# A change to a kernel

A Trainium2 kernel in raw Bass. Each change is traced through the code before it is run; then its result is given, and at the end why.

## The inputs

From the reference program:

~~~python
D_MODEL = 1024
BATCH = 1
SEQ = 256
DEPTH = 2
HEAD_DIM = 64
SB_HEADS = 4
NSA_HEADS = 8
NSA_GROUPS = 2
NSA_HPG = NSA_HEADS // NSA_GROUPS
NSA_BRANCHES = 3
MLA_HEADS = 4
MLA_NOPE = 64
MLA_ROPE = 32
MLA_V = 64
MLA_QK = MLA_NOPE + MLA_ROPE
MLA_Q_LORA = 256
MLA_KV_LORA = 128
ROPE_THETA = 10000.0
Q_BLOCK = 128
CMP_LEN = 32
CMP_STRIDE = 16
CMP_HIDDEN = 256
SEL_BLOCK = 64
SEL_TOPK = 16
N_LOCAL_BLOCKS = 2
WINDOW = 512
NUM_BUCKETS = 32
MAX_DISTANCE = 1024
N_MIXERS = 3
D_FF = 2816
N_EXPERTS = 8
TOP_K = 2
EXPERT_FF = 3584
N_DENSE_LAYERS = (DEPTH + 1) // 2
N_MOE_LAYERS = DEPTH // 2
EPS = 1e-6
NEG_INF = -1e30
FORCE = 1e30
SB_W = SB_HEADS * HEAD_DIM
NSA_QW = NSA_HEADS * HEAD_DIM
NSA_KVW = NSA_GROUPS * HEAD_DIM
IN_SPLITS = (SB_W, SB_W, SB_W,
             NSA_QW, NSA_KVW, NSA_KVW, NSA_KVW, NSA_KVW, NSA_KVW, NSA_KVW, NSA_HEADS * NSA_BRANCHES,
             MLA_Q_LORA, MLA_KV_LORA, MLA_ROPE,
             N_MIXERS * D_MODEL)
IN_COLS = sum(IN_SPLITS)
~~~

The reference program's inputs, by name, type and shape:

~~~text
x: float32 [1, 256, 1024]
rel_bias_table: float32 [32, 8]
mix_norm: float32 [2, 1024]
w_in: float32 [2, 1024, 5560]
b_gate: float32 [2, 3072]
sb_w_o: float32 [2, 256, 1024]
nsa_q_norm: float32 [2, 64]
nsa_k_norm: float32 [2, 3, 64]
nsa_cmp_pos: float32 [2, 2, 32, 64]
nsa_cmp_w1: float32 [2, 2, 2048, 256]
nsa_cmp_w2: float32 [2, 2, 256, 64]
nsa_w_o: float32 [2, 512, 1024]
mla_q_a_norm: float32 [2, 256]
mla_kv_a_norm: float32 [2, 128]
mla_w_uq: float32 [2, 256, 384]
mla_w_ukv: float32 [2, 128, 512]
mla_q_norm: float32 [2, 96]
mla_k_norm: float32 [2, 96]
mla_w_o: float32 [2, 256, 1024]
w_out: float32 [2, 1024, 1024]
ffn_norm: float32 [2, 1024]
dense_w_gate: float32 [1, 1024, 2816]
dense_w_up: float32 [1, 1024, 2816]
dense_w_down: float32 [1, 2816, 1024]
moe_router: float32 [1, 1024, 8]
moe_w_gate: float32 [1, 8, 1024, 3584]
moe_w_up: float32 [1, 8, 1024, 3584]
moe_w_down: float32 [1, 8, 3584, 1024]
~~~

## The kernel

This version passes the check below. Parts that the changes do not touch are left out, as marked.

~~~python
from contextlib import ExitStack
import concourse.bass as bass
from concourse import mybir
ALU = mybir.AluOpType
ACT = mybir.ActivationFunctionType
F32 = mybir.dt.float32
F32R = mybir.dt.float32r
U32 = mybir.dt.uint32
I32 = mybir.dt.int32
AX = mybir.AxisListType
P = 128
SEQ, D = 256, 1024
NT = SEQ // P
KD = D // P
DEPTH = 2
HD = 64
EPS = 1e-6
NEG = -1e30
SBQ, SBK, SBV = 0, 256, 512
NQ, KC, VC, KS, VS, KW, VW, NG = 768, 1280, 1408, 1536, 1664, 1792, 1920, 2048
CQ, CKV, KR, GATES = 2072, 2328, 2456, 2488
# ... lines 22 to 27 stand in the diff
FF_DENSE, FF_EXPERT, N_EXPERTS = 2816, 3584, 8
EXPERT_UNITS = FF_EXPERT // 512
DENSE_GROUPS = [(f, min(512, FF_DENSE - f)) for f in range(0, FF_DENSE, 512)]
SLOT = 4096
RING = 4
MOE_RING = 6
JOBS = ([("mla", i, hp) for i in range(NT) for hp in range(2)]
        + [(kind, i, r) for i in range(NT) for r in range(4) for kind in ("sel", "win")])
FIRST_SPARSE = {i: JOBS.index(("sel", i, 0)) for i in range(NT)}
# ... lines 37 to 82 stand in the diff
        seq += [("gate", u), ("down", u - 1), ("up", u)]
    return seq + [("down", units - 1)]
DENSE_CHUNKS = ffn_chunks(len(DENSE_GROUPS))
# ... lines 86 to 91 left out
SPLIT_BUFS = 3
PASSES_OF_RING = PAIR * len(EXPERT_CHUNKS) // MOE_RING
assert PASSES_OF_RING * MOE_RING == PAIR * len(EXPERT_CHUNKS) and DENSE_HALVES % SPLIT_BUFS == 0 and EXPERT_HALVES % SPLIT_BUFS == 0
# ... lines 95 to 106 stand in the diff
        def sem(name):
            return ctx.enter_context(nc.semaphore(name))
        ps = ctx.enter_context(nc.psum_tensor("ps", [P, 8, 512], F32))
        PROJ0 = RING * SLOT
# ... lines 111 to 114 left out
        PROBST0 = MT0 + 2048
        PCT0 = PROBST0 + 1024
        arena_at = -(-nc.sbuf_base // 32) * 32
        arena = sb("arena", [P, PCT0 + 1024])
        proj = arena[:, PROJ0:BIAS0].rearrange("p (t n) -> p t n", t=NT)
        bias = arena[:, BIAS0:TMP0].rearrange("p (h k) -> p h k", h=8)
        tmp = arena[:, TMP0:CMP0]
# ... lines 122 to 125 left out
        pcT = arena[:, PCT0:].rearrange("p (h q) -> p h q", h=8)
        def rounded(name, shape, at):
            return nc.alloc_sbuf_tensor_at(name, shape, F32R, offset=arena_at + 4 * at)
        w_hi = [rounded(f"w_hi{b}", [P, SLOT // 2], PROJ0 + b * (SLOT // 2)) for b in range(2)]
        w_lo = [rounded(f"w_lo{b}", [P, SLOT // 2], PROJ0 + SLOT + b * (SLOT // 2)) for b in range(2)]
        h_hi = rounded("h_hi", [P, KD, SEQ], PROJ0 + 2 * SLOT)
        h_lo = rounded("h_lo", [P, KD, SEQ], MT0)
# ... lines 133 to 142 left out
        hT = sb("hT", [P, KD, SEQ])
# ... lines 144 to 146 left out
        mqk = heads[:, 0:NT * 8 * MQ].rearrange("p (t h d) -> p t h d", t=NT, h=8)
        mv = heads[:, NT * 8 * MQ:].rearrange("p (t h d) -> p t h d", t=NT, h=4)
        probs = mqk[:, :, :, :].rearrange("p t h d -> p (t h d)").rearrange("p (b n) -> p b n", b=3)
        pcs = cmp_x[:, 0, 0:2, :].rearrange("p g (h n) -> p g h n", h=8)
        yT_at = -(-nc.sbuf_base // 32) * 32
# ... lines 152 to 166 stand in the diff
        trig = sb("trig", [P, 2, NT, 16])
        bgate = sb("bgate", [12, 512])
        router = sb("router", [P, KD, N_EXPERTS])
        table = sb("table", [64, 8])
# ... lines 171 to 189 left out
        NS = 2 * N_EXPERTS + 1
        xTf = xT[:, :, :].rearrange("p a b -> p (a b)")
        slots, comb = (xTf[:, o:o + NT * NS].rearrange("p (t e) -> p t e", t=NT) for o in (0, 64))
# ... lines 193 to 208 left out
        stick_tmp = tmp.rearrange("p (h k) -> p h k", h=4)
        rvec = tmp[0:8, 0:512]
        onehot = tmp[0:33, 512:1024]
        bias_dram = nc.dram_tensor("bias_by_distance", (8, 512), F32, kind="Internal").ap()
# ... lines 213 to 218 stand in the diff
        bias_out, bias_in = sem("bias_out"), sem("bias_in")
        v_done, a_done, g_done = sem("vector_done"), sem("scalar_done"), sem("gpsimd_done")
        setup_pe, setup_dve = sem("setup_pe"), sem("setup_dve")
        sq_ready, sums_ready, rstd_ready, xn_ready = sem("sq_ready"), sem("sums_ready"), sem("rstd_ready"), sem("xn_ready")
        head_sq, head_sums, head_rstd, heads_normed = sem("head_sq"), sem("head_sums"), sem("head_rstd"), sem("heads_normed")
        cmp_x_ready = sem("cmp_x_ready")
        mla_in, mla_rope_in, mla_sq, mla_sums, mla_rstd, mla_ready = (
            sem("mla_in"), sem("mla_rope_in"), sem("mla_sq"), sem("mla_sums"), sem("mla_rstd"), sem("mla_ready"))
        ng_exp = sem("ng_exp")
        stick_out = sem("stick_out")
        keys_split = sem("keys_split")
        ch_ready, ch_exp, ch_act = sem("ch_ready"), sem("ch_exp"), sem("ch_act")
        ck_sums, ck_rstd, ck_ready = sem("ck_sums"), sem("ck_rstd"), sem("ck_ready")
        stick_z, stick_ln, stick_sp, stick_t, stick_w = (
            sem("stick_z"), sem("stick_ln"), sem("stick_sp"), sem("stick_t"), sem("stick_w"))
        cmp_s, cmp_e, cmp_p = sem("cmp_s"), sem("cmp_e"), sem("cmp_p")
# ... lines 235 to 240 stand in the diff
        act_turned, a_hi_ready, a_lo_ready = sem("act_turned"), sem("a_hi_ready"), sem("a_lo_ready")
        x_dense = sem("x_dense")
        route_pe, route_dve, route_exp, routed = sem("route_pe"), sem("route_dve"), sem("route_exp"), sem("routed")
        now_ready, pick_ready = sem("now_ready"), sem("pick_ready")
        gathered, gains_applied, e_hi_ready, e_lo_ready = sem("gathered"), sem("gains_applied"), sem("e_hi_ready"), sem("e_lo_ready")
        put_turned, putT_ready = sem("put_turned"), sem("putT_ready")
        ye_ready, ye_copied, spread, added = sem("ye_ready"), sem("ye_copied"), sem("spread"), sem("added")
        x_final, out_done = sem("x_final"), sem("out_done")
        def bank(key):
            return uses[key][0]
        def bank_taken_over(pe, key):
            b, n = uses[key]
            if n > 0:
                pe.wait_ge(bank_free[b], n)
        def bank_written(eng, key):
            b, n = uses[key]
            eng.wait_ge(bank_full[b], n + 1)
        def bank_read(eng, key):
            b, n = uses[key]
            eng.wait_ge(bank_free[b], n + 1)
        def slot_of(key):
# ... lines 262 to 278 stand in the diff
            return arena[:, s * SLOT:s * SLOT + k * w].rearrange("p (k w) -> p k w", k=k)
        block = ctx.enter_context(nc.Block())
        @block.sync
        def _(sp):
            def rows(ap):
# ... lines 284 to 290 stand in the diff
                elif kind == "wo":
                    bank_written(sp, (L, "y", NT - 1, 1, 2))
                elif kind == "wout":
                    bank_written(sp, (L, "out", NT - 1, 1))
                else:
                    sp.wait_ge(lo_ready, 2 * DENSE_CHUNKS.index((kind, key[2])) + 2)
            sp.dma_start(x[:, :, :], a["x"][0].rearrange("(t p) d -> p t d", p=P)).then_inc(x_in, 16)
# ... lines 298 to 307 stand in the diff
                    parts = [(slot_view(s, KD, w), rows(a["w_in"][L, :, c0:c0 + w]))]
                elif kind == "small":
                    v = slot_view(s, 1, 1536)[:, 0, :]
                    parts = [(v[:, 0:768].rearrange("p (k w) -> p k w", k=2), rows(a["mla_w_uq"][L])),
# ... lines 312 to 330 left out
                for dst, src in parts:
                    sp.dma_start(dst, src).then_inc(full, 16)
            def expert_loads(pair, first_expert, first=False):
                for o in range(PAIR):
                    for m, (kind, u) in enumerate(EXPERT_CHUNKS):
                        n = o * len(EXPERT_CHUNKS) + m
                        if not first or n >= MOE_RING:
                            sp.wait_ge(lo_ready, pair * (PAIR * EXPERT_HALVES) + (DENSE_HALVES + 2 * (n - MOE_RING + 1)))
# ... lines 339 to 346 left out
                        if kind == "down":
                            src = a["moe_w_down"][0, one, 512 * u:512 * u + 512, :]
                        else:
                            src = a["moe_w_" + kind][0, one, :, 512 * u:512 * u + 512]
                        sp.dma_start(expert_slot(n, *chunk_shape(kind, 512)),
                                     src.rearrange("e (k p) n -> p (e k) n", p=P)).then_inc(slot_full[slot_order[n % MOE_RING]], 16)
# ... lines 353 to 355 left out
            sp.wait_ge(routed, 2)
# ... lines 357 to 360 left out
            sp.wait_ge(x_final, 1)
            sp.dma_start(out[0].rearrange("(t p) d -> p t d", p=P), x[:, :, :]).then_inc(out_done, 16)
            sp.wait_ge(out_done, 16)
        @block.gpsimd
        def _(pool):
            g = [0]
            def link(ins):
                g[0] += 1
                ins.then_inc(g_done, 1)
                pool.wait_ge(g_done, g[0])
            link(nc.gpsimd.memset(gain_rows, 0.0))
            link(nc.gpsimd.memset(table[32:64, :], NEG))
# ... lines 373 to 380 stand in the diff
                                         base=0, pattern=[[-1, P]], channel_multiplier=1))
            link(nc.gpsimd.memset(stick_mask[:, :], 0.0))
            for c in (0, 256):
                link(nc.gpsimd.affine_select(out=stick_mask[:, c:c + P], in_=stick_mask[:, c:c + P],
                                             compare_op=ALU.is_ge, fill=NEG, base=-1, pattern=[[1, P]],
# ... lines 386 to 398 left out
            def inverse_norm(s, n, done):
                link(nc.gpsimd.tensor_scalar(s, s, 1.0 / n, EPS, ALU.mult, ALU.add))
                w = s.shape[-1]
                nc.gpsimd.tensor_tensor(s, s, mhalf[0:s.shape[0], 0:w], ALU.pow).then_inc(done, 1)
# ... lines 403 to 426 left out
        def _(act_e):
            c = [0]
            def link(ins):
                c[0] += 1
                ins.then_inc(a_done, 1)
                act_e.wait_ge(a_done, c[0])
            act = nc.scalar.activation
# ... lines 434 to 457 stand in the diff
                        act_e.wait_ge(x_in, 16)
                    elif N % 2:
                        bank_read(act_e, (N // 2, "out", t, 0))
                        bank_read(act_e, (N // 2, "out", t, 1))
                    else:
# ... lines 463 to 473 stand in the diff
                read_out(key, proj[:, t, c0:c0 + w], ps[:, bank(key), 0:w])
# ... lines 475 to 489 stand in the diff
                for t in range(NT):
                    key = (L, "xt", t, 0)
                    read_out(key, xT[:, 0:4, P * t:P * t + P], ps[:, bank(key), :].rearrange("p (j q) -> p j q", j=4))
                projection_out(L, 6, 0)
                for t in range(NT):
# ... lines 495 to 499 left out
                    nc.scalar.copy(mqk[:, t, 4:8, 0:HD], both[:, :, 0:HD]).then_inc(mla_in, 1)
                    nc.scalar.copy(mv[:, t, :, :], both[:, :, HD:P]).then_inc(bank_free[bank(key)], 1)
                for t in range(NT):
                    act_e.wait_ge(mla_in, NT * L + t + 1)
                    bank_read(act_e, (L, "uq", t))
                    act_e.wait_ge(mla_rope_in, L + 1)
                    act_e.wait_ge(*((head_sums, NT * L + NT) if t == 0 else (mla_sums, NT * L + 1)))
                    act(tmp[:, 0:768], mqk[:, t, :, :].rearrange("p h d -> p (h d)"), ACT.Square).then_inc(mla_sq, 1)
# ... lines 508 to 518 left out
                act(tmp, tmp, ACT.Ln, bias=1.0).then_inc(stick_ln, 1)
# ... lines 520 to 529 left out
                for hp in range(2):
                    key = (L, "sbo", hp)
                    act_e.wait_ge(stick_out, 2 * L + hp + 1)
                    nc.scalar.copy(yT[:, hp, :], ps[:, bank(key), 0:SEQ]).then_inc(bank_free[bank(key)], 1)
# ... lines 534 to 582 left out
            def ffn_rounded_parts(chunks, q0, n0, tiles, widths, landed, slot, gate_bank, turn_bank, extra=None):
# ... lines 584 to 590 left out
                for m, (kind, u) in enumerate(chunks):
                    rows, cols = chunk_shape(kind, widths[u])
                    src = slot(m, rows, cols).rearrange("p k w -> p (k w)")
# ... lines 594 to 623 left out
            def put_out(it):
                act_e.wait_ge(put_turned, it + 1)
                nc.scalar.copy(putT, ps[:, 1, 0:SEQ]).then_inc(putT_ready, 1)
            def gathered_rounded(it):
                for h in range(2):
                    act_e.wait_ge(gains_applied, it * 2 + (h + 1))
                    nc.scalar.copy(e_hi[:, 4 * h:4 * h + 4, :], gathered_f[h].rearrange("p (j s) -> p j s", j=4)).then_inc(e_hi_ready, 1)
            gathered_rounded(0)
            act_e.sem_inc(ye_ready, 1)
            def expert(pair, o):
# ... lines 634 to 643 left out
                nc.scalar.copy(ye[:, 0:512], ps[:, 4, :]).then_inc(ye_ready, 1)
# ... lines 645 to 654 left out
        def _(dve):
            c = [0]
            V = nc.vector
            def link(ins):
                c[0] += 1
                ins.then_inc(v_done, 1)
                dve.wait_ge(v_done, c[0])
# ... lines 662 to 668 left out
            def residual_norm(L, which, col):
                N = 2 * L + (which == "norm2")
                for t in range(NT):
# ... lines 672 to 678 stand in the diff
            def projection_out(L, c_, t):
                c0, w = CHUNKS[c_]
# ... lines 681 to 691 stand in the diff
                V.tensor_reduce(sums[:, t, 0:18], tmp[:, 0:1152].rearrange("p (h d) -> p h d", d=HD), AX.X, ALU.add)
                V.tensor_reduce(sums[:, t, 18:19], tmp[:, 1152:1408], AX.X, ALU.add)
                V.tensor_reduce(sums[:, t, 19:20], tmp[:, 1408:1536], AX.X, ALU.add).then_inc(head_sums, 1)
                dve.wait_ge(head_rstd, NT * L + t + 1)
                q = proj[:, t, NQ:NQ + 512].rearrange("p (g r d) -> p g r d", g=2, r=4)
                pairs = xn[:, t, 0:512].rearrange("p (r g d) -> p g r d", r=4, g=2)
                for g in range(2):
                    V.tensor_tensor(pairs[:, g], q[:, g], bc(sums[:, t, 4 * g:4 * g + 4], HD), ALU.mult)
                for c0, n, s0 in ((KS, 2, 12), (KW, 2, 16)):
                    v = proj[:, t, c0:c0 + n * HD].rearrange("p (h d) -> p h d", d=HD)
                    V.tensor_tensor(v, v, bc(sums[:, t, s0:s0 + n], HD), ALU.mult)
                V.tensor_scalar(proj[:, t, CQ:CQ + 256], proj[:, t, CQ:CQ + 256], sums[:, t, 18:19], None, ALU.mult)
                V.tensor_scalar(proj[:, t, CKV:CKV + P], proj[:, t, CKV:CKV + P], sums[:, t, 19:20], None,
                                ALU.mult).then_inc(heads_normed, 1)
            def turned_mixer_inputs(L, t):
# ... lines 707 to 710 left out
                V.tensor_scalar(xT[:, 4:8, q], ps[:, bank(key), :].rearrange("p (j q) -> p j q", j=4),
                                gains[:, g0 + G_Q:g0 + G_Q + 1], None, ALU.mult).then_inc(bank_free[bank(key)], 1)
# ... lines 713 to 715 left out
                for kv in range(2):
                    for g in range(2):
                        for par in range(2):
                            src = b[64 * g:64 * g + 64, (2 + kv) * P:(3 + kv) * P].rearrange("p (m j) -> p m j", j=2)
# ... lines 720 to 725 left out
            def latent_heads(L, t):
# ... lines 727 to 743 left out
                link(V.tensor_tensor(r[:, 3], x1, sin, ALU.mult))
                V.tensor_tensor(x1, r[:, 0], r[:, 1], ALU.subtract)
                V.tensor_tensor(x2, r[:, 2], r[:, 3], ALU.add).then_inc(mla_ready, 1)
# ... lines 747 to 760 stand in the diff
                link(V.reciprocal(flat, flat))
                projection_out(L, 5, 1)
# ... lines 763 to 768 stand in the diff
                    bank_read(dve, (L, "uq", t))
                    bank_read(dve, (L, "ukv", t))
# ... lines 771 to 794 left out
                V.tensor_copy(ckv_c[0:N_CMP, :, :], ps[0:N_CMP, bank(key), 0:4 * HD].rearrange("p (f d) -> p f d", f=4)).then_inc(bank_free[bank(key)], 1)
# ... lines 796 to 811 left out
                for h in range(4):
                    key = (L, "S", h)
                    bank_written(dve, key)
                    V.tensor_tensor(stick[:, h, :], stick[:, h, :], ps[:, bank(key), 0:384],
                                    ALU.subtract).then_inc(bank_free[bank(key)], 1)
# ... lines 817 to 819 left out
                if L == 0:
                    for h in range(8):
                        key = (0, "flip", h)
                        bank_written(dve, key)
                        V.tensor_copy(bias[:, h, :], ps[:, bank(key), 0:384]).then_inc(bank_free[bank(key)], 1)
# ... lines 825 to 853 left out
                for t in range(NT):
                    dve.wait_ge(gates_ready, NT * L + t + 1)
                    for h in range(2):
                        to = xn[:, t, 512 * h:512 * h + 512]
                        for m in range(3):
                            key = (L, "y", t, h, m)
                            gate = proj[:, t, GATES + D * m + 512 * h:GATES + D * m + 512 * h + 512]
# ... lines 861 to 917 left out
            def ffn_remainders(chunks, q0, n0, tiles, widths, slot, up_bank, turn_bank, extra=None):
# ... lines 919 to 933 left out
                for m, (kind, u) in enumerate(chunks):
                    rows, cols = chunk_shape(kind, widths[u])
                    src = slot(m, rows, cols).rearrange("p k w -> p (k w)")
# ... lines 937 to 1005 left out
            def pick_tokens(it, first=False):
# ... lines 1007 to 1010 left out
                V.tensor_copy(now[:, 2:4], comb[:, :, bass.ds(it, 1)].rearrange("p t o -> p (t o)")).then_inc(now_ready, 1)
# ... lines 1012 to 1017 left out
            def gathered_out(it):
# ... lines 1019 to 1023 left out
                for h in range(2):
                    dve.wait_ge(e_hi_ready, it * 2 + (h + 1))
                    V.tensor_tensor(e_lo[:, 4 * h:4 * h + 4, :], gathered_f[h].rearrange("p (j s) -> p j s", j=4),
                                    e_hi[:, 4 * h:4 * h + 4, :].bitcast(F32), ALU.subtract).then_inc(e_lo_ready, 1)
# ... lines 1028 to 1058 left out
        @block.tensor
        def _(pe):
            mm, turn = nc.tensor.matmul, nc.tensor.transpose
# ... lines 1062 to 1071 stand in the diff
                    ins = turn(ps[:, bank(key), P * j:P * j + P], xn[:, t, P * (4 * h + j):P * (4 * h + j + 1)], ident[:, :])
                done(ins, key)
            def turned_norm(L, which):
# ... lines 1075 to 1078 left out
                        turn_residual((L, which, t, h), t, h)
            def project(L, c, t):
                c0, w = CHUNKS[c]
# ... lines 1082 to 1099 stand in the diff
                pairs = [xn[:, t, P * r:P * r + P] for r in range(4)]
                sources = [[p[:, c0:c0 + P] for c0 in (SBQ, SBQ + P, SBK, SBK + P)], pairs,
                           [p[:, c0:c0 + P] for c0 in (KS, KW, KC, VC)],
# ... lines 1103 to 1109 left out
            def latent_up(L, t):
                small = slot_view(slot_of((L, "small")), 1, 1536)[:, 0, :]
# ... lines 1112 to 1122 left out
            def compress_hidden(L):
# ... lines 1124 to 1127 left out
                for kv in range(2):
                    weights_landed(pe, (L, "w1", kv))
                    w1 = slot_view(slot_of((L, "w1", kv)), 16, 256)
# ... lines 1131 to 1142 left out
            def compress_out(L):
                key = (L, "c2")
                small = slot_view(slot_of((L, "small")), 1, 1536)[:, 0, :]
# ... lines 1146 to 1155 left out
            def job_scores(L, j):
# ... lines 1157 to 1160 left out
                for h in range(2):
# ... lines 1162 to 1164 left out
                    else:
                        row = (8 if kind == "sel" else 9) + 2 * h
# ... lines 1167 to 1186 left out
            def job_value(L, j):
# ... lines 1188 to 1196 left out
                for h in range(2):
# ... lines 1198 to 1206 left out
                                 stop=(kind == "mla" and kc == i))
                    if kind == "win":
                        ins = mm(o, ckv_c[0:N_CMP, 2 + h, :], pcT[0:N_CMP, 4 * h + r, :], start=False, stop=True)
# ... lines 1210 to 1222 stand in the diff
                for t in range(NT):
                    bank_read(pe, (L, "xt", t, 0))
                for h in range(4):
# ... lines 1226 to 1250 left out
                for h in range(4):
# ... lines 1252 to 1256 left out
                    done(mm(b[:, SEQ:SEQ + P], tri_ge[:, :], stick_tmp[:, h, SEQ:SEQ + P], start=True, stop=True), key)
                if L == 0:
                    pe.wait_ge(bias_in, 16)
# ... lines 1260 to 1266 stand in the diff
                    key = (L, "sc", i)
                    bank_taken_over(pe, key)
                    for h in range(8):
# ... lines 1270 to 1304 left out
                wo = [slot_view(slot_of((L, "wo", k)), 4, D) for k in range(2)]
# ... lines 1306 to 1320 left out
                wout = [slot_view(slot_of((L, "wout", k)), 4, D) for k in range(2)]
# ... lines 1322 to 1332 left out
            def ffn(chunks, q0, n0, tiles, widths, hi, lo, gate_bank, up_bank, turn_bank, y_bank, before_last=None,
                    before_last_down=None, y_free=None, extra=None):
                T = len(tiles)
                def products(q, kind, u, half):
                    rows, cols = chunk_shape(kind, widths[u])
                    rows //= 2
                    wh, wl = (v[q % SPLIT_BUFS][:, 0:rows * cols].rearrange("p (k w) -> p k w", k=rows) for v in (w_hi, w_lo))
                    first = half == 0 and (kind != "down" or u == 0)
                    last = half == 1 and (kind != "down" or u == len(widths) - 1)
# ... lines 1342 to 1462 left out
def shape_constants():
# ... lines 1464 to 1469 left out
    onehot = np.zeros((33, 512), np.float32)
# ... lines 1471 to 1475 left out
    trig = np.stack([np.cos(ang), np.sin(ang)]).astype(np.float32)
    return onehot, np.ascontiguousarray(trig.reshape(2, NT, P, 16).transpose(2, 0, 1, 3))
def kernel(**inputs):
# ... lines 1479 to 1484 left out
    onehot, trig = shape_constants()
# ... lines 1486 to 1493 left out
~~~

## The check

Each version is built for the chip and then run in the instruction-level simulator with its race detector on. The run must end, and the outputs must be finite and agree with the reference within bounds. A version can fail by a data race, a semaphore race, a deadlock, NaN or inf, wrong values, a read of memory that it has not written, or a refusal by the build. The simulator fills memory that was never written with NaN and refuses most reads of bytes that still belong to an earlier tile. The race detector takes semaphore waits and drains, with what follows from them, as order. Queue order serves between TensorE's matmuls and transposes, except in the row-tile case below; on another engine it does not order a compute instruction's write after an earlier compute instruction's read, whatever the distance. It also counts as data races, when nothing orders them, two engines on one PSUM bank and 32-partition quadrant, reads included; two matmuls from different row tiles of one tiling mode into one bank and quadrant; and two Pool instructions in which different Q7 cores both read or both write the same 16 partitions, the cores being counted from each operand's start partition. A wait on an engine's compute instruction covers its earlier compute instructions. Most reads of SBUF or PSUM bytes last written under another tensor's name are refused, padding included.

## Change 1, to the kernel above

~~~diff
--- before.py
+++ after.py
@@ -22,6 +22,8 @@
 IN_COLS = 5560
 CHUNKS = [(c, min(512, GATES - c)) for c in range(0, GATES, 512)] + [(c, 512) for c in range(GATES, IN_COLS, 512)]
 N_MIX_CHUNKS = 5
+SPLIT_CHUNKS = 7
+IN_HALVES = 2 * SPLIT_CHUNKS
 N_CMP = 15
 CMP_ROWS = 2 * 16 + N_CMP
 MQ = 96
@@ -37,46 +39,52 @@
 LAG_TURN, LAG_PV = 2, 3
 STEPS = len(JOBS) + LAG_PV
 LATE_GATES = {2 + 3 * n: (8 + n // 2, n % 2) for n in range(6)}
-def pool_plan(order, banks):
-    assert len(set(order)) == len(order)
-    return {key: (banks[k % len(banks)], k // len(banks)) for k, key in enumerate(order)}
 def bank_uses():
-    turn, proj, score, outp = [], [], [], []
+    banks = {"turn": (0, 1), "proj": (2, 3), "score": (4, 5), "outp": (6, 7), "wide": (2, 3, 4, 5)}
+    turns, count, plan = {kind: 0 for kind in banks}, [0] * 8, {}
+    def use(kind, keys):
+        for key in keys:
+            b = banks[kind][turns[kind] % len(banks[kind])]
+            assert key not in plan
+            plan[key] = (b, count[b])
+            turns[kind] += 1
+            count[b] += 1
     for L in range(DEPTH):
-        turn += [(L, "norm1", t, h) for t in range(NT) for h in range(2)]
-        turn += [(L, "xt", t, b) for t in range(NT) for b in range(4)]
-        turn += [(L, "kct")]
-        turn += [(L, "mt", t, b) for t in range(NT) for b in range(2)]
+        use("turn", [(L, "norm1", t, h) for t in range(NT) for h in range(2)])
+        use("turn", [(L, "xt", t, b) for t in range(NT) for b in range(4)])
+        use("turn", [(L, "kct")])
+        use("turn", [(L, "mt", t, b) for t in range(NT) for b in range(2)])
         for j, (kind, i, r) in enumerate(JOBS):
             if j == FIRST_SPARSE[i]:
-                turn += [(L, "pc", i, h) for h in range(2)]
-            turn += [(L, "p", j)]
-        turn += [(L, "merge", t, h) for t in range(NT) for h in range(2)]
-        turn += [(L, "norm2", t, h) for t in range(NT) for h in range(2)]
-        proj += [(L, "proj", c, t) for c in range(7) for t in range(NT)]
-        proj += [(L, w, t) for t in range(NT) for w in ("uq", "ukv")]
-        proj += [(L, "c1"), (L, "c1t")] + [(L, "proj", 7, t) for t in range(NT)] + [(L, "c2")]
-        proj += [(L, "proj", *LATE_GATES[s]) for s in sorted(LATE_GATES)]
-        proj += [(L, "y", t, h, m) for t in range(NT) for h in range(2) for m in range(3)]
-        proj += [(L, "out", t, h) for t in range(NT) for h in range(2)]
-        score += [(L, "z", h) for h in range(4)] + [(L, "S", h) for h in range(4)]
-        score += [(L, "sc", i) for i in range(NT)] + [(L, "s", j) for j in range(len(JOBS))]
+                use("turn", [(L, "pc", i, h) for h in range(2)])
+            use("turn", [(L, "p", j)])
+        use("turn", [(L, "merge", t, h) for t in range(NT) for h in range(2)])
+        use("turn", [(L, "norm2", t, h) for t in range(NT) for h in range(2)])
+        use("wide", [(L, "proj", c, t) for c in range(SPLIT_CHUNKS) for t in range(NT)])
+        use("proj", [(L, w, t) for t in range(NT) for w in ("uq", "ukv")])
+        use("proj", [(L, "c1"), (L, "c1t")] + [(L, "proj", 7, t) for t in range(NT)] + [(L, "c2")])
+        use("proj", [(L, "proj", *LATE_GATES[s]) for s in sorted(LATE_GATES)])
+        use("proj", [(L, "y", t, h, m) for t in range(NT) for h in range(2) for m in range(3)])
+        use("proj", [(L, "out", t, h) for t in range(NT) for h in range(2)])
+        use("score", [(L, "z", h) for h in range(4)] + [(L, "S", h) for h in range(4)])
+        use("score", [(L, "sc", i) for i in range(NT)] + [(L, "s", j) for j in range(len(JOBS))])
         if L == 0:
-            outp += [(L, "flip", h) for h in range(8)]
-        outp += [(L, "sbo", hp) for hp in range(2)] + [(L, "mlao", i, hp) for i in range(NT) for hp in range(2)]
-        outp += [(L, "nsao", i, r) for i in range(NT) for r in range(4)]
-    plan = {}
-    for order, banks in ((turn, (0, 1)), (proj, (2, 3)), (score, (4, 5)), (outp, (6, 7))):
-        plan.update(pool_plan(order, banks))
+            use("outp", [(L, "flip", h) for h in range(8)])
+        use("outp", [(L, "sbo", hp) for hp in range(2)] + [(L, "mlao", i, hp) for i in range(NT) for hp in range(2)])
+        use("outp", [(L, "nsao", i, r) for i in range(NT) for r in range(4)])
     return plan
 def weight_chunks():
-    seq = []
+    seq, slots = [], []
     for L in range(DEPTH):
-        seq += [(L, "in", c) for c in range(7)] + [(L, "small"), (L, "w1", 0), (L, "w1", 1)]
-        seq += [(L, "in", c) for c in range(7, 11)] + [(L, "wo", 0), (L, "wo", 1), (L, "wout", 0), (L, "wout", 1)]
+        seq += [(L, "in", c) for c in range(SPLIT_CHUNKS)] + [(L, "small"), (L, "w1", 0), (L, "w1", 1)]
+        slots += [0, 1, 2, 0, 1, 2, 0] + [1, 2, 3]
+        seq += [(L, "in", c) for c in range(SPLIT_CHUNKS, 11)] + [(L, "wo", 0), (L, "wo", 1), (L, "wout", 0), (L, "wout", 1)]
+        slots += [0, 1, 2, 3] + [0, 1, 2, 3]
         if L == 0:
             seq += [(L, kind, g) for kind, g in DENSE_CHUNKS]
-    return seq
+            slots += [m % RING for m in range(len(DENSE_CHUNKS))]
+    assert len(seq) == len(slots)
+    return seq, slots
 def ffn_chunks(units):
     seq = [("gate", 0), ("up", 0)]
     for u in range(1, units):
@@ -95,12 +103,12 @@
 G_MIX, G_FFN, G_LAYER = 0, DEPTH * KD, 2 * DEPTH * KD
 G_Q, G_KCMP, G_KSEL, G_KWIN, G_QA, G_KVA, G_PER_LAYER = 0, 1, 2, 3, 4, 6, 7
 G_ROWS = G_LAYER + DEPTH * G_PER_LAYER
-SMALL_IN = 16 * (8 + 8 * DEPTH)
+GAINS_IN, SMALL_IN = 16 * (2 + 6 * DEPTH), 16 * (6 + 2 * DEPTH)
 def trunk(nc, a, out):
     uses = bank_uses()
-    chunk_seq = weight_chunks()
+    chunk_seq, chunk_slots = weight_chunks()
     chunk_no = {key: n for n, key in enumerate(chunk_seq)}
-    slot_no = {key: n % RING for n, key in enumerate(chunk_seq)}
+    slot_no = dict(zip(chunk_seq, chunk_slots))
     with ExitStack() as ctx:
         def sb(name, shape, dt=F32):
             return ctx.enter_context(nc.sbuf_tensor(name, shape, dt))
@@ -152,15 +160,18 @@
         yT = sb("yT", [P, 8, SEQ])
         w_hi.append(nc.alloc_sbuf_tensor_at("w_hi2", [P, SLOT // 2], F32R, offset=heads_at))
         w_lo.append(nc.alloc_sbuf_tensor_at("w_lo2", [P, SLOT // 2], F32R, offset=yT_at))
+        n_hi, n_lo = w_hi[2][:, :].rearrange("p (k q) -> p k q", k=KD), h_lo
+        in_hi = [rounded(f"in_hi{b}", [P, SLOT // 2], 3 * SLOT + b * (SLOT // 2)) for b in range(2)]
+        in_lo = [w_lo[2], rounded("in_lo1", [P, SLOT // 2], PROBST0)]
         ident = sb("ident", [P, P])
         tri_ge = sb("tri_ge", [P, P])
         ones = sb("ones", [P, P])
         stick_mask = sb("stick_mask", [P, 384])
         causal = sb("causal", [P, SEQ])
         gain_rows = pcT[:, 0, :]
-        pos_rows = pcT[0:64, 1, :]
+        pos_rows = tmp[0:64, 1024:1024 + P]
         rope_tmp = pcT[:, 0:4, :]
-        flip = pcT[:, 4, :]
+        flip = sb("flip", [P, P])
         gains = sb("gains", [P, 64])
         posT = sb("posT", [P, 4, 16])
         mla_gain = sb("mla_gain", [P, DEPTH, 2, MQ])
@@ -213,6 +224,7 @@
         bank_full = [sem(f"bank{b}_full") for b in range(8)]
         bank_free = [sem(f"bank{b}_free") for b in range(8)]
         slot_full = [sem(f"slot{s}_full") for s in range(MOE_RING)]
+        gains_in = sem("gains_in")
         small_in = sem("small_in")
         x_in = sem("x_in")
         consts_ready = sem("consts_ready")
@@ -235,6 +247,8 @@
         max_ready, exp_ready, probs_ready, pv_done = sem("max_ready"), sem("exp_ready"), sem("probs_ready"), sem("pv_done")
         gates_ready, merged, x_mixed = sem("gates_ready"), sem("merged"), sem("x_mixed")
         h_hi_ready, h_lo_ready = sem("h_hi_ready"), sem("h_lo_ready")
+        n_hi_ready, n_lo_ready = sem("n_hi_ready"), sem("n_lo_ready")
+        in_hi_ready, in_lo_ready, in_used = sem("in_hi_ready"), sem("in_lo_ready"), sem("in_used")
         hi_ready, lo_ready = sem("hi_ready"), sem("lo_ready")
         half_done = sem("half_done")
         silu_done, act_ready = sem("silu_done"), sem("act_ready")
@@ -262,17 +276,25 @@
             return slot_no[key]
         landed_value, slot_total = [], [0] * MOE_RING
         for n, key in enumerate(chunk_seq):
-            slot_total[n % RING] += 16 * {"small": 4, "wo": 3}.get(key[1], 1)
-            landed_value.append(slot_total[n % RING])
+            slot_total[slot_no[key]] += 16 * {"small": 4, "wo": 3}.get(key[1], 1)
+            landed_value.append(slot_total[slot_no[key]])
         def weights_landed(pe, key):
-            n = chunk_no[key]
-            pe.wait_ge(slot_full[n % RING], landed_value[n])
+            pe.wait_ge(slot_full[slot_no[key]], landed_value[chunk_no[key]])
         def expert_slot(n, k, w):
             o = slot_at[slot_order[n % MOE_RING]]
             return arena[:, o:o + k * w].rearrange("p (k w) -> p k w", k=k)
         def expert_landed(eng, pair, n):
             s = slot_order[n % MOE_RING]
             eng.wait_ge(slot_full[s], pair * (16 * PASSES_OF_RING) + (slot_total[s] + 16 * (n // MOE_RING + 1)))
+        def projection_half_used(eng, L, j):
+            if j % 2:
+                bank_written(eng, (L, "proj", j // 2, NT - 1))
+            else:
+                eng.wait_ge(in_used, L * SPLIT_CHUNKS + (j // 2 + 1))
+        def projection_half(L, j):
+            w = KD // 2 * CHUNKS[j // 2][1]
+            o = slot_of((L, "in", j // 2)) * SLOT + w * (j % 2)
+            return arena[:, o:o + w], w
         def chunk_shape(kind, w):
             return (w // P, D) if kind == "down" else (KD, w)
         def slot_view(s, k, w):
@@ -284,7 +306,9 @@
                 return ap.rearrange("(k p) n -> p k n", p=P)
             def chunk_free(key):
                 L, kind = key[0], key[1]
-                if kind == "in":
+                if kind == "in" and key[2] < SPLIT_CHUNKS:
+                    sp.wait_ge(in_lo_ready, L * IN_HALVES + 2 * key[2] + 2)
+                elif kind == "in":
                     bank_written(sp, (L, "proj", key[2], NT - 1))
                 elif kind in ("small", "w1"):
                     bank_written(sp, (L, "c2"))
@@ -298,10 +322,21 @@
             for n, key in enumerate(chunk_seq):
                 L, kind = key[0], key[1]
                 if n == 1:
-                    sp.wait_ge(small_in, SMALL_IN)
-                if n >= RING:
-                    chunk_free(chunk_seq[n - RING])
-                s = n % RING
+                    sp.dma_start(table[0:32, :], a["rel_bias_table"]).then_inc(small_in, 16)
+                    sp.dma_start(onehot, a["bucket_onehot"]).then_inc(small_in, 16)
+                    sp.dma_start(pos_rows, a["nsa_cmp_pos"].rearrange("l k (m j) d -> (l k m) (j d)", j=2)).then_inc(small_in, 16)
+                    sp.dma_start(trig[:, :, :, :], a["rope_tables"]).then_inc(small_in, 16)
+                    sp.dma_start(bgate[:, :], a["b_gate"].rearrange("l (c n) -> (l c) n", n=512)).then_inc(small_in, 16)
+                    sp.dma_start(router[:, :, :], a["moe_router"][0].rearrange("(k p) e -> p k e", p=P)).then_inc(small_in, 16)
+                    for l_ in range(DEPTH):
+                        sp.dma_start(mla_gain[:, l_, 0, :], a["mla_q_norm"][l_].partition_broadcast(P)).then_inc(small_in, 16)
+                        sp.dma_start(mla_gain[:, l_, 1, :], a["mla_k_norm"][l_].partition_broadcast(P)).then_inc(small_in, 16)
+                s = slot_no[key]
+                before = [k for k in chunk_seq[:n] if slot_no[k] == s]
+                if before:
+                    chunk_free(before[-1])
+                if kind == "w1" and s == 3:
+                    bank_written(sp, (L, "proj", SPLIT_CHUNKS - 1, NT - 1))
                 full = slot_full[s]
                 if kind == "in":
                     c0, w = CHUNKS[key[2]]
@@ -373,8 +408,8 @@
             link(nc.gpsimd.memset(ident[:, :], 0.0))
             link(nc.gpsimd.affine_select(out=ident[:, :], in_=ident[:, :], compare_op=ALU.not_equal, fill=1.0,
                                          base=0, pattern=[[-1, P]], channel_multiplier=1))
-            link(nc.gpsimd.memset(flip, 0.0))
-            link(nc.gpsimd.affine_select(out=flip, in_=flip, compare_op=ALU.not_equal, fill=1.0,
+            link(nc.gpsimd.memset(flip[:, :], 0.0))
+            link(nc.gpsimd.affine_select(out=flip[:, :], in_=flip[:, :], compare_op=ALU.not_equal, fill=1.0,
                                          base=-(P - 1), pattern=[[1, P]], channel_multiplier=1))
             link(nc.gpsimd.memset(ones[:, :], 1.0))
             link(nc.gpsimd.affine_select(out=tri_ge[:, :], in_=ones[:, :], compare_op=ALU.is_ge, fill=0.0,
@@ -434,24 +469,16 @@
             def read_out(key, dst, src):
                 bank_written(act_e, key)
                 nc.scalar.copy(dst, src).then_inc(bank_free[bank(key)], 1)
-            act_e.dma_start(table[0:32, :], a["rel_bias_table"]).then_inc(small_in, 16)
-            act_e.dma_start(onehot, a["bucket_onehot"]).then_inc(small_in, 16)
-            act_e.dma_start(pos_rows, a["nsa_cmp_pos"].rearrange("l k (m j) d -> (l k m) (j d)", j=2)).then_inc(small_in, 16)
-            act_e.dma_start(trig[:, :, :, :], a["rope_tables"]).then_inc(small_in, 16)
-            act_e.dma_start(bgate[:, :], a["b_gate"].rearrange("l (c n) -> (l c) n", n=512)).then_inc(small_in, 16)
-            act_e.dma_start(router[:, :, :], a["moe_router"][0].rearrange("(k p) e -> p k e", p=P)).then_inc(small_in, 16)
             act_e.wait_ge(g_done, 1)
-            act_e.dma_start(gain_rows[G_MIX:G_MIX + 16, :], a["mix_norm"].rearrange("l (r c) -> (l r) c", c=P)).then_inc(small_in, 16)
-            act_e.dma_start(gain_rows[G_FFN:G_FFN + 16, :], a["ffn_norm"].rearrange("l (r c) -> (l r) c", c=P)).then_inc(small_in, 16)
+            act_e.dma_start(gain_rows[G_MIX:G_MIX + 16, :], a["mix_norm"].rearrange("l (r c) -> (l r) c", c=P)).then_inc(gains_in, 16)
+            act_e.dma_start(gain_rows[G_FFN:G_FFN + 16, :], a["ffn_norm"].rearrange("l (r c) -> (l r) c", c=P)).then_inc(gains_in, 16)
             for L in range(DEPTH):
                 r = G_LAYER + L * G_PER_LAYER
                 for half in (0, HD):
-                    act_e.dma_start(gain_rows[r + G_Q:r + G_Q + 1, half:half + HD], a["nsa_q_norm"][L:L + 1, :]).then_inc(small_in, 16)
-                    act_e.dma_start(gain_rows[r + G_KCMP:r + G_KCMP + 3, half:half + HD], a["nsa_k_norm"][L]).then_inc(small_in, 16)
-                act_e.dma_start(gain_rows[r + G_QA:r + G_QA + 2, :], a["mla_q_a_norm"][L].rearrange("(r c) -> r c", c=P)).then_inc(small_in, 16)
-                act_e.dma_start(gain_rows[r + G_KVA:r + G_KVA + 1, :], a["mla_kv_a_norm"][L:L + 1, :]).then_inc(small_in, 16)
-                act_e.dma_start(mla_gain[:, L, 0, :], a["mla_q_norm"][L].partition_broadcast(P)).then_inc(small_in, 16)
-                act_e.dma_start(mla_gain[:, L, 1, :], a["mla_k_norm"][L].partition_broadcast(P)).then_inc(small_in, 16)
+                    act_e.dma_start(gain_rows[r + G_Q:r + G_Q + 1, half:half + HD], a["nsa_q_norm"][L:L + 1, :]).then_inc(gains_in, 16)
+                    act_e.dma_start(gain_rows[r + G_KCMP:r + G_KCMP + 3, half:half + HD], a["nsa_k_norm"][L]).then_inc(gains_in, 16)
+                act_e.dma_start(gain_rows[r + G_QA:r + G_QA + 2, :], a["mla_q_a_norm"][L].rearrange("(r c) -> r c", c=P)).then_inc(gains_in, 16)
+                act_e.dma_start(gain_rows[r + G_KVA:r + G_KVA + 1, :], a["mla_kv_a_norm"][L:L + 1, :]).then_inc(gains_in, 16)
             def residual_squares(N):
                 for t in range(NT):
                     if N == 0:
@@ -463,11 +490,12 @@
                         act_e.wait_ge(x_dense, t + 1)
                     act(xn[:, t, :], x[:, t, :], ACT.Square, accum_out=ssum[:, t:t + 1]).then_inc(sq_ready, 1)
             residual_squares(0)
-            act_e.wait_ge(setup_dve, 1)
-            act_e.dma_start(bias_dram, rvec).then_inc(bias_out, 16)
-            act_e.wait_ge(bias_out, 16)
-            toeplitz = bass.AP(bias_dram.tensor, 0, [[1, P], [512, 8], [1, 384]])
-            act_e.dma_start(bias, toeplitz).then_inc(bias_in, 16)
+            def bias_to_sbuf():
+                act_e.wait_ge(setup_dve, 1)
+                act_e.dma_start(bias_dram, rvec).then_inc(bias_out, 16)
+                act_e.wait_ge(bias_out, 16)
+                toeplitz = bass.AP(bias_dram.tensor, 0, [[1, P], [512, 8], [1, 384]])
+                act_e.dma_start(bias, toeplitz).then_inc(bias_in, 16)
             def projection_out(L, c, t):
                 c0, w = CHUNKS[c]
                 key = (L, "proj", c, t)
@@ -475,15 +503,34 @@
             def mixers(L):
                 if L > 0:
                     residual_squares(2 * L)
-                for c_ in range(N_MIX_CHUNKS):
-                    projection_out(L, c_, 0)
-                for t in range(NT):
+                def projection_rounded(j):
+                    weights_landed(act_e, (L, "in", j // 2))
+                    if j >= 2:
+                        projection_half_used(act_e, L, j - 2)
+                    src, w = projection_half(L, j)
+                    nc.scalar.copy(in_hi[j % 2][:, 0:w], src).then_inc(in_hi_ready, 1)
+                def head_squares(t):
                     for c_ in range(1, N_MIX_CHUNKS):
                         bank_read(act_e, (L, "proj", c_, t))
                     if t == 1:
                         act_e.wait_ge(head_sums, NT * L + 1)
                     act(tmp[:, 0:1152], proj[:, t, NQ:NQ + 1152], ACT.Square).then_inc(head_sq, 1)
                     act(tmp[:, 1152:1536], proj[:, t, CQ:CQ + 384], ACT.Square).then_inc(head_sq, 1)
+                for j in range(2):
+                    projection_rounded(j)
+                for t in range(NT):
+                    for h in range(2):
+                        bank_read(act_e, (L, "norm1", t, h))
+                        v = (slice(None), slice(4 * h, 4 * h + 4), slice(P * t, P * t + P))
+                        nc.scalar.copy(n_hi[v], hT[v]).then_inc(n_hi_ready, 1)
+                for j in range(2, IN_HALVES):
+                    projection_rounded(j)
+                    if j % 2 and j // 2 <= N_MIX_CHUNKS:
+                        projection_out(L, j // 2 - 1, 0)
+                    if j // 2 > N_MIX_CHUNKS:
+                        head_squares(j % 2)
+                    if L == 0 and j == 4:
+                        bias_to_sbuf()
                 for t in range(NT):
                     act(ngate[:, t, :], proj[:, t, NG:NG + 24], ACT.Exp, scale=-1.0).then_inc(ng_exp, 1)
                 projection_out(L, 5, 0)
@@ -672,7 +719,7 @@
                     dve.wait_ge(rstd_ready, NT * N + t + 1)
                     V.tensor_scalar(xn[:, t, :], x[:, t, :], ssum[:, t:t + 1], None, ALU.mult).then_inc(xn_ready, 1)
                 if N == 0:
-                    setup()
+                    setup_gains()
                 for t in range(NT):
                     for h in range(2):
                         turned_with_gains((L, which, t, h), hT[:, 4 * h:4 * h + 4, P * t:P * t + P], col + 4 * h)
@@ -681,11 +728,13 @@
                 key = (L, "proj", c_, t)
                 bank_written(dve, key)
                 V.tensor_copy(proj[:, t, c0:c0 + w], ps[:, bank(key), 0:w]).then_inc(bank_free[bank(key)], 1)
-            def setup():
+            def setup_gains():
                 dve.wait_ge(setup_pe, 1)
                 link(V.tensor_copy(gains[:, :], ps[:, 6, 0:64]))
+            def setup_small():
+                dve.wait_ge(setup_pe, 2)
                 V.tensor_copy(posT[:, :, :].rearrange("p a b -> p (a b)"), ps[:, 6, P:P + 64])
-                dve.wait_ge(setup_pe, 2)
+                dve.wait_ge(setup_pe, 3)
                 V.tensor_copy(rvec, ps[0:8, 7, :]).then_inc(setup_dve, 1)
             def head_norms(L, t):
                 dve.wait_ge(head_sq, 2 * (NT * L + t) + 2)
@@ -747,14 +796,22 @@
             def mixers(L):
                 residual_norm(L, "norm1", G_MIX + KD * L)
                 g0 = G_LAYER + L * G_PER_LAYER
-                for c_ in range(N_MIX_CHUNKS):
-                    projection_out(L, c_, 1)
-                for t in range(NT):
-                    bank_read(dve, (L, "proj", 4, t))
-                    ins = V.tensor_copy(mqk[:, t, 4:8, HD:MQ], proj[:, t, KR:KR + 32].unsqueeze(1).to_broadcast([P, 4, 32]))
-                ins.then_inc(mla_rope_in, 1)
-                for t in range(NT):
-                    head_norms(L, t)
+                for t in range(NT):
+                    for h in range(2):
+                        v = (slice(None), slice(4 * h, 4 * h + 4), slice(P * t, P * t + P))
+                        dve.wait_ge(n_hi_ready, 4 * L + 2 * t + h + 1)
+                        V.tensor_tensor(n_lo[v], hT[v], n_hi[v].bitcast(F32), ALU.subtract).then_inc(n_lo_ready, 1)
+                for j in range(IN_HALVES):
+                    src, w = projection_half(L, j)
+                    dve.wait_ge(in_hi_ready, L * IN_HALVES + j + 1)
+                    V.tensor_tensor(in_lo[j % 2][:, 0:w], src, in_hi[j % 2][:, 0:w].bitcast(F32),
+                                    ALU.subtract).then_inc(in_lo_ready, 1)
+                    if j % 2 and 1 <= j // 2 <= N_MIX_CHUNKS:
+                        projection_out(L, j // 2 - 1, 1)
+                    if j // 2 > N_MIX_CHUNKS:
+                        head_norms(L, j % 2)
+                    if L == 0 and j == 2:
+                        setup_small()
                 dve.wait_ge(ng_exp, NT * L + NT)
                 flat = ngate[:, :, :].rearrange("p t n -> p (t n)")
                 link(V.tensor_scalar(flat, flat, 1.0, None, ALU.add))
@@ -763,6 +820,10 @@
                 for t in range(NT):
                     turned_mixer_inputs(L, t)
                 projection_out(L, 6, 1)
+                for t in range(NT):
+                    bank_read(dve, (L, "proj", 4, t))
+                    ins = V.tensor_copy(mqk[:, t, 4:8, HD:MQ], proj[:, t, KR:KR + 32].unsqueeze(1).to_broadcast([P, 4, 32]))
+                ins.then_inc(mla_rope_in, 1)
                 for t in range(NT):
                     latent_heads(L, t)
                 for t in range(NT):
@@ -1062,10 +1123,12 @@
             def done(ins, key):
                 ins.then_inc(bank_full[bank(key)], 1)
             pe.wait_ge(consts_ready, 1)
-            pe.wait_ge(small_in, SMALL_IN)
-            turn(ps[:, 6, 0:P], gain_rows, ident[:, :])
-            turn(ps[:, 6, P:P + 64], pos_rows, ident[0:64, 0:64]).then_inc(setup_pe, 1)
-            mm(ps[0:8, 7, :], table[0:33, 0:8], onehot, start=True, stop=True).then_inc(setup_pe, 1)
+            pe.wait_ge(gains_in, GAINS_IN)
+            turn(ps[:, 6, 0:P], gain_rows, ident[:, :]).then_inc(setup_pe, 1)
+            def setup_small():
+                pe.wait_ge(small_in, SMALL_IN)
+                turn(ps[:, 6, P:P + 64], pos_rows, ident[0:64, 0:64]).then_inc(setup_pe, 1)
+                mm(ps[0:8, 7, :], table[0:33, 0:8], onehot, start=True, stop=True).then_inc(setup_pe, 1)
             def turn_residual(key, t, h):
                 bank_taken_over(pe, key)
                 for j in range(4):
@@ -1082,18 +1145,42 @@
                 key = (L, "proj", c, t)
                 bank_taken_over(pe, key)
                 weights_landed(pe, (L, "in", c))
-                if c == 0:
-                    for h in range(2):
-                        bank_read(pe, (L, "norm1", t, h))
                 wv = slot_view(slot_of((L, "in", c)), KD, w)
                 b = ps[:, bank(key), 0:w]
+                for k in range(KD):
+                    mm(b, hT[:, k, P * t:P * t + P], wv[:, k, :], start=(k == 0), stop=False)
+                done(add_gate_bias(L, c, b), key)
+            def add_gate_bias(L, c, b):
+                row = 6 * L + c - N_MIX_CHUNKS
+                return mm(b, ident[0:12, row:row + 1].to_broadcast([12, P]), bgate[0:12, :], start=False, stop=True)
+            def project_split(L, c):
+                w = CHUNKS[c][1]
+                rows = KD // 2
+                keys = [(L, "proj", c, t) for t in range(NT)]
                 gate = c >= N_MIX_CHUNKS
-                for k in range(KD):
-                    ins = mm(b, hT[:, k, P * t:P * t + P], wv[:, k, :], start=(k == 0), stop=(k == KD - 1 and not gate))
-                if gate:
-                    row = 6 * L + c - N_MIX_CHUNKS
-                    ins = mm(b, ident[0:12, row:row + 1].to_broadcast([12, P]), bgate[0:12, :], start=False, stop=True)
-                done(ins, key)
+                for half in range(2):
+                    j = 2 * c + half
+                    wh, wl = (v[j % 2][:, 0:rows * w].rearrange("p (k w) -> p k w", k=rows) for v in (in_hi, in_lo))
+                    pe.wait_ge(in_hi_ready, L * IN_HALVES + j + 1)
+                    for t in range(NT):
+                        if half == 0:
+                            bank_taken_over(pe, keys[t])
+                        if c == 0:
+                            pe.wait_ge(n_lo_ready, 4 * L + 2 * t + half + 1)
+                        for k in range(rows):
+                            for n, part in enumerate((n_hi, n_lo)):
+                                mm(ps[:, bank(keys[t]), 0:w], part[:, rows * half + k, P * t:P * t + P], wh[:, k, :],
+                                   start=(half == 0 and k == 0 and n == 0), stop=False)
+                    pe.wait_ge(in_lo_ready, L * IN_HALVES + j + 1)
+                    for t in range(NT):
+                        b = ps[:, bank(keys[t]), 0:w]
+                        for k in range(rows):
+                            last = half == 1 and k == rows - 1 and not gate
+                            ins = mm(b, n_hi[:, rows * half + k, P * t:P * t + P], wl[:, k, :], start=False, stop=last)
+                        if half == 1:
+                            done(add_gate_bias(L, c, b) if gate else ins, keys[t])
+                    if half == 0:
+                        ins.then_inc(in_used, 1)
             def turn_mixer_inputs(L, t):
                 pe.wait_ge(heads_normed, NT * L + t + 1)
                 p = proj[:, t, :]
@@ -1210,13 +1297,13 @@
                 ins.then_inc(pv_done, 1)
             def mixers(L):
                 turned_norm(L, "norm1")
-                for c in range(6):
-                    for t in range(NT):
-                        project(L, c, t)
+                for c in range(SPLIT_CHUNKS - 1):
+                    project_split(L, c)
+                    if L == 0 and c == 0:
+                        setup_small()
                 for t in range(NT):
                     turn_mixer_inputs(L, t)
-                for t in range(NT):
-                    project(L, 6, t)
+                project_split(L, SPLIT_CHUNKS - 1)
                 for t in range(NT):
                     latent_up(L, t)
                 compress_hidden(L)
@@ -1260,7 +1347,7 @@
                     for h in range(8):
                         key = (0, "flip", h)
                         bank_taken_over(pe, key)
-                        done(mm(ps[:, bank(key), 0:384], flip, bias[:, h, :], start=True, stop=True), key)
+                        done(mm(ps[:, bank(key), 0:384], flip[:, :], bias[:, h, :], start=True, stop=True), key)
                 bank_read(pe, (L, "kct"))
                 pe.wait_ge(keys_split, L + 1)
                 for i in range(NT):
~~~

### Trace

1. The hunks in order:
   - Constants: SPLIT_CHUNKS=7, IN_HALVES=14.
   - `bank_uses`: counts uses per bank; new kind "wide" on banks 2-5 for proj 0-6.
   - `weight_chunks`: explicit slots; slot 3 is kept out of in 0-6.
   - `GAINS_IN`/`SMALL_IN` split; new `in_hi` in slot 3, `in_lo` over yT and PROBST0, `n_hi` over heads, `n_lo`=h_lo; `flip` and `pos_rows` moved.
   - New semaphores; `landed_value` and `weights_landed` go by slot; `projection_half_used` and `projection_half` added.
   - SP: new `chunk_free` arm, small loads at n==1, extra wait for w1 in slot 3.
   - Pool: `flip[:, :]`.
   - ACT: gain loads, `bias_to_sbuf` at j==4, rounding loop.
   - DVE: setup split in two, remainders, rope copy later.
   - PE: `setup_small`, `project_split`, flip operand.

2. Banks. Wide index is 2c+t. For L=0, chunk 0 takes banks 2,3; chunk 1 takes 4,5; chunk 2 takes 2,3 with n=1; chunk 6 takes 2,3 with n=3. Fourteen uses leave L=1 starting at bank 4, so t=0 stays on an even bank (ACT) and t=1 on an odd one (DVE). Does the count follow PE order? Then come uq on bank 2 and ukv on bank 3 (n=4), and z on 4, whose last wide use was proj 5. In PE order latent_up and scores follow chunk 6, so each bank's count agrees. Chunk 2 waits for chunk 0's readers through `bank_taken_over`.

3. Slots. L=0 in 0-6 use 0,1,2,0,1,2,0. in 3 waits `in_lo_ready` 2, meaning both halves of in 0 were read by DVE. ACT's reads precede, because DVE waits `in_hi_ready`. small uses slot 1 after in 4; w1 0 uses slot 2 after in 5; w1 1 uses slot 3. Slot 3 has no earlier chunk at L=0 but holds `in_hi`; the line `bank_written(sp, (L, "proj", SPLIT_CHUNKS - 1, NT - 1))` closes that. in 8 waits c2, which needs only w1, small and proj 7 in slot 0, so nothing loops. wo 0, wo 1, wout 0, wout 1 in slots 0-3 follow in 7-10. The 18 dense chunks end with m=15 in slot 3, 16 in slot 0, 17 in slot 1, 14 in slot 2; L=1 in 0-2 wait their `lo_ready`. The expert loads' first waits stand in left-out lines; that the changed slots of wo and wout do no harm there is likely.

4. DMA counts. Gain loads: 2 plus, per layer, 2 halves times 2 plus 2, hence 14 = 2+6·2. Small: 6+4=10 = 6+2·2. Both agree, each with its own semaphore.

5. Is there a cycle in setup? PE turns gains (setup_pe 1), DVE `setup_gains` waits 1. PE runs project_split(0), needing in_hi 1-2, n_lo 1-4 and in_lo 1-2; ACT rounds j=0,1 before n_hi and DVE does n_lo, then j=0,1. PE then runs `setup_small` (2, 3). ACT j=2 waits `in_used` 1, DVE j=2 follows in_hi 3, then waits setup_pe 3. ACT at j==4 waits setup_dve. No cycle. Bank 6: PE's posT turn comes after n_lo waits, which follow DVE's linked gains copy, so no conflict. Bank 7 is read only after setup_pe 3, and the flips are held behind `bias_in`.

6. Steady loop. ACT j=3 waits proj(0,1) full before overwriting in_hi[1], then evacuates chunk 0; DVE does likewise. DVE's overwrite of in_lo[j%2] is covered by the same ACT wait through in_hi_ready: the `in_used` increment sits on half 0's last lo product, t=1, and the odd case on the bank's final matmul. Matmuls complete in program order, as the Trainium skill's tensor engine page says, so t=0's products are covered. At j=11 chunk 4 is evacuated; j=12 waits in_used 6 (chunk 5 half 0); j=13 waits proj(5,1). Chunk 5 uses banks 4,5 released at j=9. PE then waits heads_normed from head_norms at j=12,13, and ACT's head_squares(1) waits head_sums from DVE j=12, which precedes it. It ends; `in_used` totals 7 per layer, as the formula expects.

7. Overlaps. in_lo1 is 2048 words from PROBST0: 1024 of probsT plus 1024 of pcT. gain_rows lies there; PE's turn of it is finished before DVE passes setup_pe 1. flip would have been overwritten, but it now has its own tensor. pos_rows at tmp 1024:1152 is clear of rvec and onehot (0:1024); ACT overwrites tmp at j=12, after setup and after `bias_out`. n_hi fills heads: 1536+512=2048 words. Can the rope copy hit live n_hi? It now follows `projection_out(L, 6, 1)`, which waits on PE's last product. ACT's mqk writes follow uq/ukv banks. rope_tmp over in_lo1 also follows that wait; ACT's sbo copies into yT over in_lo0 come after stick_out, later still.

8. Second layer. ACT writes in_hi over slot 3, which ACT and DVE read for dense m=15. residual_squares(2) waits x_dense from DVE, which by then has done its remainders, themselves behind hi_ready. n_hi, n_lo and in_lo follow dense PE reads through the same chain. The exact x_dense line is not printed. Reads under another name: w1, in 10, wo and wout refill slot 3 by DMA in full (4096 words); mqk, yT and pcT are rewritten before use in the printed lines. Unwritten padding of pcT is not visible, though `pcT[0:N_CMP` bounds one read.

9. Operands. F32R tensors are written by a copy and a subtract, the remainder reading `.bitcast(F32)`; this mirrors e_lo. Chunk 4 has w=440, halves of 1760 words, offset 1760, matching the KD·w layout. Group flags: start only at half 0, k=0, n=0 per bank; stop at half 1's last or on the bias. t=0 and t=1 lie in different banks, so one start does not clear the other's bits. Each chunk sums hi·hi, lo·hi and hi·lo; only lo·lo is dropped. bgate is first used at chunk 5, after PE waited SMALL_IN. row = 6L+c-5 runs from 0 to 11.

10. DVE same-engine reads: n_lo reads hT behind n_hi_ready, which ACT raises after bank_free from the hT write. head_norms for t=1 reads proj written by DVE; head_sq comes after ACT's bank_read, which covers it. project() lost its norm1 wait, but PE already passed n_lo. Space grows by 512 bytes per partition for flip; the total cannot be formed.

11. No fault was followed to a failure. The riskiest access is the in_hi/in_lo double buffer over slot 3, PROBST0 and yT; `projection_half_used(act_e, L, j - 2)` and the proj 6 wait before w1 close it. The remaining doubt is in the unprinted lines and the SBUF total. The forecast is a pass.

Verdict before the run: it passes the check (chance of passing: 80 in 100).

### Result

The version passed the check.

## Why change 1 passed

A near version failed with a data race:

~~~text
RaceCondition: Single-core race (core 0)
WRITE(in_lo1_63) without proper synchronization with prior op WRITE(arena) that updates small_in to 48, but this WRITE only waited on small_in >= 0. The prior op is SDMA packets on HWDGE queue of SP (qSPDynamicHW) engines 0,1,2,3,4,5,6,7,8,9,10,11,12,13,14,15 (#4 on engine 0).
Prior Instruction I-71 :  SP DMACopy out=[dt.float32@arena_set+36080:[[36976, 64], [1, 128]]] in=[dt.float32@in_nsa_cmp_pos_dram_set:[[128, 64], [1, 128]]] queue=qSPDynamicHW mode=Copy oob_is_err=True cce_op=AluOpType.bypass single_packet=False ant_dge_precooked=False  update:S[small_in]+=16
[cut]
~~~

From that version to this one:

~~~diff
--- before.py
+++ after.py
@@ -170,5 +170,5 @@
         causal = sb("causal", [P, SEQ])
         gain_rows = pcT[:, 0, :]
-        pos_rows = pcT[0:64, 1, :]
+        pos_rows = tmp[0:64, 1024:1024 + P]
         rope_tmp = pcT[:, 0:4, :]
         flip = sb("flip", [P, P])
~~~

The tightest place is `in_lo[1]`, which change 1 lays over 2048 words from `PROBST0`, so it covers all of `pcT`. DVE writes it at j=1 of layer 0, and PE runs `setup_small()`, with `pe.wait_ge(small_in, SMALL_IN)`, only after `project_split(0, 0)`, which needs that write. Any small load still aimed at `pcT` would therefore meet the remainder write with nothing between them.

The near version kept `pos_rows = pcT[0:64, 1, :]`. Its message names exactly that pair: the SP copy of `in_nsa_cmp_pos_dram_set`, taking `small_in` to 48, against a write of `in_lo1_63` that "only waited on small_in >= 0". The offset agrees: 36976 - 36080 = 896 = 7·128 words, so the target starts 128 words into `pcT`, its second row.

The passing line `pos_rows = tmp[0:64, 1024:1024 + P]` moves the target. In `tmp`, `rvec` and `onehot` end at 1024, and ACT first overwrites these words in `head_squares(0)` at j=12, after `bias_to_sbuf` at j=4 has waited `setup_dve`, which follows `setup_pe` 3. `gain_rows` may stay in `pcT`: PE turns it behind `GAINS_IN`, and DVE waits `setup_pe` 1 in `setup_gains` before any remainder. The rule, that a compute engine's overwrite must be ordered after a DMA's completion, is in the message; the DMA page gives the completion semaphore as the ordering.

On a chip. No chip run of this version is shown, and a pass in the simulator leaves that open.

The trace in hindsight. The forecast was right. Step 7 decided it: it placed `in_lo1` over `pcT`, cleared `gain_rows` through `setup_pe` 1 and `pos_rows` through its place in `tmp`. It did not say that the small loads are unordered with the remainder write, which is one reason the move is necessary. Step 11 credits the buffer to `projection_half_used(act_e, L, j - 2)` and the proj 6 wait; those order its reuse, not this first write. One clause is false: step 8 counts wo among the chunks that refill slot 3, but `slots += [0, 1, 2, 3] + [0, 1, 2, 3]` puts wo 0 and wo 1 in slots 0 and 1, as step 3 had it, and of those four only wout 1 in slot 3; the conclusion does not hang on it. The step 8 doubts over x_dense and `pcT` padding rested on left-out lines; the pass settles them for the simulator, and the space total too.

To carry over. When scratch space is given a new, earlier user and some input loads move to a later semaphore wait, check for each load into that space that its completion is waited for before the new user's first write.
